# A change to a kernel

A Trainium2 kernel in raw Bass. Each change is traced through the code before it is run; then its result is given, and at the end why.

## The inputs

From the reference program:

~~~python
D_MODEL = 1024
BATCH = 1
SEQ = 256
DEPTH = 1
PLE_DIM = 256
EPS = 1e-6
GLA_HEADS = 4
GLA_DK = D_MODEL // 2 // GLA_HEADS
GLA_DV = D_MODEL // GLA_HEADS
GLA_RANK = 16
GLA_TAU = 16.0
GLA_CHUNK = 64
GLA_QK_W = GLA_HEADS * GLA_DK
GLA_V_W = GLA_HEADS * GLA_DV
ATT_GROUPS = ((128, 1), (512, 4), (2048, 16))
ATT_HEADS_PER_GROUP = 4
ATT_HEAD_DIM = 128
N_ATT_GROUPS = len(ATT_GROUPS)
N_ATT_HEADS = N_ATT_GROUPS * ATT_HEADS_PER_GROUP
ATT_W = ATT_HEADS_PER_GROUP * ATT_HEAD_DIM
ATT_BLOCK = 128
REL_BUCKETS = 32
REL_MAX_DIST = 2048
D_FF = 4 * D_MODEL
NEG_INF = -1e30
SPLIT_SIZES = (GLA_QK_W, GLA_QK_W, GLA_V_W, GLA_V_W, GLA_RANK,
               N_ATT_GROUPS * 3 * ATT_W, 2 * D_MODEL)
IN_COLS = sum(SPLIT_SIZES)
DEPTH_2 = 2
CHUNK = 64
N_MIXERS = 2
N_CONV_LAYERS = (DEPTH_2 + 1) // 2
N_MLA_LAYERS = DEPTH_2 // 2
D_FF_2 = 2816
FFN_RES_WEIGHT = 0.5
CONV_WIDTH = 31
N_HEADS = 8
QK_NOPE = 128
QK_ROPE = 64
V_HEAD = 128
Q_LORA = 512
KV_LORA = 256
Q_BLOCK = 128
def setup_inputs(seed=0):
    out = dict(first_inputs(seed))
    for name, value in second_inputs(seed + 1).items():
        if name != "x":
            out[name + "_2"] = value
    return out
def setup_inputs(seed=0):
    import zlib
    import numpy as np
    out = dict(_drawn_inputs(seed))
    spreads = {}
    factors = {'ln1': 3.483,
     'b_a': 3.555,
     'gla_gn': 7.559,
     'ln2': 3.054,
     'ln3': 54.508,
     'ffn_norm1_2': 5.117,
     'mix_norm_2': 4.343,
     'ffn_norm2_2': 5.973,
     'conv_norm_2': 4.15,
     'mla_q_norm_2': 8.0,
     'mla_kv_norm_2': 8.0,
     'final_norm_2': 8.084}
    for name, (base, spread) in spreads.items():
        noise = np.random.default_rng([zlib.crc32(name.encode()), seed]).standard_normal(out[name].shape)
        drawn = base * np.exp(spread * noise) if base else spread * noise
        out[name] = __import__('jax').numpy.asarray(drawn.astype(out[name].dtype))
    for name, factor in factors.items():
        out[name] = (out[name] * factor).astype(out[name].dtype)
    return out
~~~

## The kernel

This version passes the check below. Parts that the changes do not touch are left out, as marked.

~~~python
from contextlib import ExitStack
import numpy as np
import concourse.bass as bass
from concourse import mybir
F32 = mybir.dt.float32
F32R = mybir.dt.float32r
BF16 = mybir.dt.bfloat16
I32 = mybir.dt.int32
ACT = mybir.ActivationFunctionType
ALU = mybir.AluOpType
AX_X = mybir.AxisListType.X
P = 128
D = 1024
T = 256
NT = T // P
NC = D // P
# ... lines 17 to 19 left out
ROUND_AHEAD = 5
REST_AHEAD = 4
PLE = 256
GLA_H, GLA_DK, GLA_DV, GLA_RANK, GLA_CHUNK = 4, 128, 256, 16, 64
GLA_QK, GLA_V = GLA_H * GLA_DK, GLA_H * GLA_DV
ATT_GROUPS = ((128, 1), (512, 4), (2048, 16))
ATT_G, ATT_H, HD = 3, 4, 128
ATT_W = ATT_H * HD
REL_BUCKETS, REL_MAX_DIST = 32, 2048
NEG = -1e30
FF1, FF2 = 4 * D, 2816
CONV_W = 31
# ... lines 32 to 34 left out
BIAS_N = 384
# ... lines 36 to 39 left out
GAINS = (("ln1", 8), ("ln2", 8), ("ln3", 8), ("gla_gn", 8), ("ln_f", 8), ("ffn_norm1_2", 16),
         ("mix_norm_2", 16), ("ffn_norm2_2", 16), ("conv_norm_2", 8), ("mla_q_norm_2", 4),
         ("mla_kv_norm_2", 2), ("final_norm_2", 8))
GAIN_AT, _n = {}, 0
for _name, _c in GAINS:
    GAIN_AT[_name] = _n
    _n += _c
GAIN_N = _n
# ... lines 48 to 83 left out
    def __init__(self, name, src, groups, kns, moving, evac, layout="F", width=W, loop=None):
        self.name, self.src, self.groups, self.kns = name, src, groups, kns
# ... lines 86 to 97 left out
def program(nc, a, out):
    with ExitStack() as ctx:
        def sb(name, shape, dt=F32):
            return ctx.enter_context(nc.sbuf_tensor(name, shape, dt))
        def sem(name):
            return ctx.enter_context(nc.semaphore(name))
# ... lines 104 to 106 left out
        parts = sb("parts", [P, 32, 2, T], F32R)
        raw_guard = nc.sbuf_tensor("raw", [P, RING, 4, 2, W], F32)
        raw = raw_guard.__enter__()
        raw_guard.__exit__(None, None, None)
        wsplit = sb("wsplit", [P, RING, 4, 2, W], F32R)
        xa = sb("xa", [P, NC, 2, T], F32R)
        x = sb("x", [P, NC, T])
        extra = sb("extra", [P, 12, T])
        val = sb("val", [P, 2, T])
        t1 = sb("t1", [P, 2, T])
# ... lines 117 to 122 stand in the diff
        rstd2 = sb("rstd2", [P, T])
        root_tok = sb("root_tok", [P, NT])
        rstd_tok = sb("rstd_tok", [P, NT])
        ident = sb("ident", [P, P])
        ones = sb("ones", [P, P])
        tri = sb("tri", [P, P])
        flip = sb("flip", [P, P])
        gain = sb("gain", [P, GAIN_N])
        taps = sb("taps", [P, 2 * P])
        quad = sb("quad", [P, 32])
        ropec = sb("ropec", [P, 1 + P])
        cos = sb("cos", [P, T])
        sin = sb("sin", [P, T])
        consts = sb("consts", [P, 3])
        gain_both = sb("gain_both", [P, NC])
        gain_sq = sb("gain_sq", [P, NC])
        blast = sb("blast", [P, 16])
        mask = sb("mask", [1, 2, P], BF16)
        sbias = sb("sbias", [P, 2, ATT_G, T])
        logit = sb("logit", [P, 9 * P])
        probT = work[:, :, :].rearrange("p a b -> p (a b)")[:, 0:9 * P]
        wa2 = sbias[0:GLA_RANK + 1, 1, 0:2, :].rearrange("p a b -> p (a b)")
        ha = sbias[0:32, 1, 2, :]
        stat = sb("stat", [P, 24])
        gain_rows = logit[0:GAIN_N, 0:P]
        dw_rows = sbias[:, 0, 0, :]
        relrow = t1[0:REL_BUCKETS + 1, 0, 0:ATT_G * ATT_H]
        onehot = probT[0:REL_BUCKETS + 1, :]
        posi = t1[:, 1, :].bitcast(I32)
        bias_dram = nc.dram_tensor("bias_rows", (ATT_G, ATT_H, BIAS_N), F32, kind="Internal").ap()
        ps = ctx.enter_context(nc.psum_tensor("ps", [P, 2, 2, 512], F32))
        misc = ctx.enter_context(nc.psum_tensor("misc", [P, 4, 512], F32))
# ... lines 155 to 163 left out
        relout = flat(56, 5)[0:ATT_H, 0:ATT_G * BIAS_N]
        def rows(ap):
            return ap.rearrange("(k p) n -> p k n", p=P)
        def cols(ap, at=0, width=W):
# ... lines 168 to 179 left out
        w_in = a["w_in"][0]
# ... lines 181 to 255 left out
        after = {"w_out": "mlp1", "mlp2": "w_pg", "pw2": "ffn2_up0", "ffn1_down0": "pw1", "ffn2_down0": "ffn1_up1",
                 "ffn1_down1": "mla_a", "w_o": "ffn2_up1"}
# ... lines 258 to 276 left out
        def shift_copy(i, h, q):
            at = CONV_W - 1 - h
# ... lines 279 to 281 left out
        def softmax_places(ng, par):
            n, par = ng * P, par % 3
            at = par * 3 * P
# ... lines 285 to 294 left out
        s_rows = sem("s_rows")
        s_setup = sem("s_setup")
        s_x = sem("s_x")
        s_p = sem("s_p")
        s_rel = sem("s_rel")
        s_bias = [sem(f"s_bias{b}") for b in range(2)]
        s_out = sem("s_out")
        s_dw = sem("s_dw")
        pads_zero = sem("pads_zero")
        copied_act = sem("copied_act")
        copied_dve = sem("copied_dve")
        copied_pool = sem("copied_pool")
        conv_w_ready = sem("conv_w_ready")
        raw_landed = [sem(f"raw_landed{i}") for i in range(RING)]
        hi_done = sem("hi_done")
        lo_done = sem("lo_done")
        used = sem("used")
        val_done = sem("val_done")
        ready = sem("ready")
        gate_in = sem("gate_in")
        gate_out = sem("gate_out")
        new_x = sem("new_x")
        squared = sem("squared")
        summed = sem("summed")
        norm_sum = sem("norm_sum")
        norm_root = sem("norm_root")
# ... lines 321 to 326 stand in the diff
        s_pe = sem("s_pe")
        s_dv = sem("s_dv")
        s_ac = sem("s_ac")
        order = {"pe": {}, "dv": {}, "ac": {}}
        def name_steps(engine, names):
            for n in names:
# ... lines 333 to 350 stand in the diff
            e.wait_ge(s_pe, order["pe"][n])
        def dv_did(e, n):
            e.wait_ge(s_dv, order["dv"][n])
        def ac_did(e, n):
            e.wait_ge(s_ac, order["ac"][n])
        def locate(s):
            return blocks[s]
# ... lines 358 to 377 stand in the diff
                kn = p.kns[j]
                if p.evac[0] in ("swiglu", "glu"):
                    where = (lin(g // 2, per // 2, i), g % 2)
                else:
                    where = lin(g, per, i)
                pieces = p.src(where, p.k0[j], kn)
                for c, n, src in pieces:
                    sp.dma_start(raw[:, s0 % RING, 0:kn, 1, c:c + n], src).then_inc(raw_landed[s0 % RING], 16)
            for p in phases:
                for groups, turns in p.segments():
# ... lines 388 to 391 left out
                    else:
                        with sp.Fori(0, turns) as i:
# ... lines 394 to 396 left out
            dv_did(sp, "out")
            sp.dma_start(out[0].rearrange("(t p) n -> p t n", p=P),
                         flat(0, 8).rearrange("p (t n) -> p t n", t=NT)).then_inc(s_out, 16)
            sp.wait_ge(s_out, 16)
# ... lines 401 to 405 left out
        def _(pe):
            mm = nc.tensor.matmul
            def product_group(p, g, i, per, first):
# ... lines 409 to 412 left out
                for j, kn in enumerate(p.kns):
# ... lines 414 to 416 left out
                    for kk in range(kn):
                        k = p.k0[j] + kk
                        if first:
                            pe.wait_ge(ready, p.ready + k + 1)
# ... lines 421 to 435 left out
            def conv_sum(early):
# ... lines 437 to 442 left out
                for c in range(2):
                    last = mm(conv_ss, ones[:, :], acc[:, c, :] if early else sq[:, (q + 3) % 2, c, :],
# ... lines 445 to 447 left out
            def norm_sum_step(name, width=2, token=False):
# ... lines 449 to 452 left out
                for c in range(2):
                    last = mm(misc[:, 3, 0:T], ones[:, :], acc[:, c, :], start=(c == 0), stop=(c == 1),
                              skip_group_check=True)
                if token:
                    for t in range(NT):
                        for c in range(2):
                            last = mm(misc[:, 3, T + t:T + t + 1], acc[:, c, t * P:(t + 1) * P], ones[:, 0:1],
                                      start=False, stop=(c == 1), skip_group_check=True)
# ... lines 461 to 485 stand in the diff
                    pe.wait_ge(kept, 1)
                    for t in range(NT):
                        last = mm(misc[:, t, :], ha[0:GLA_RANK + 1, t * P:(t + 1) * P], wa2,
                                  start=True, stop=True)
                    last.then_inc(s_pe, 1)
                if k == "cum":
                    dv_did(pe, "log")
                    for h in range(GLA_H):
                        for t in range(NT):
                            last = mm(misc_flat[:, h * T + t * P:h * T + (t + 1) * P],
                                      flat(32, 4)[:, t * GLA_QK + h * P:t * GLA_QK + (h + 1) * P], tri[:, :],
                                      start=True, stop=True, skip_group_check=True)
                    last.then_inc(s_pe, 1)
                if k == "scores":
                    dv_did(pe, "gla_in")
                    for h in range(GLA_H):
                        for t in range(NT):
                            last = mm(misc_flat[:, (h * NT + t) * P:(h * NT + t + 1) * P],
                                      plain[:, 28 + h, t * P:(t + 1) * P], plain[:, h, t * P:(t + 1) * P],
                                      start=True, stop=True, skip_group_check=True)
                    last.then_inc(s_pe, 1)
# ... lines 507 to 510 left out
                    last.then_inc(s_pe, 1)
                if k in ("upd0", "upd2"):
                    ac_did(pe, "ktok")
                    dv_did(pe, "attn")
                    for n in range(2) if k == "upd0" else (2,):
# ... lines 516 to 518 left out
                        for h in range(GLA_H):
                            at = (n % 2) * 1024 + h * GLA_DV
# ... lines 521 to 524 left out
                        last.then_inc(s_pe, 1)
                if k == "o":
# ... lines 527 to 540 left out
                    last.then_inc(s_pe, 1)
                if k == "osum":
# ... lines 543 to 547 left out
                    last.then_inc(s_pe, 1)
            def attend(name, step, ng, qk, value, bias=None, par=0):
                l0, l1, p0, p1, _ = softmax_places(ng, par)
                if step == "qk":
# ... lines 552 to 564 left out
                    last.then_inc(s_pe, 1)
                if step == "pT":
# ... lines 567 to 571 left out
                    last.then_inc(s_pe, 1)
                if step == "pv":
# ... lines 574 to 583 left out
                    last.then_inc(s_pe, 1)
# ... lines 585 to 595 left out
            def conv_pair(i):
# ... lines 597 to 606 left out
                last.then_inc(s_pe, 1)
            def rope_turns():
                pe.wait_ge(kept, by["uq_rope"].kept0 + 2)
                for n in range(2):
# ... lines 611 to 613 left out
                    last.then_inc(s_pe, 1)
                mm(misc[:, 2, 0:T], ropec[:, 1:1 + P], plain[:, 6, :], start=True, stop=True).then_inc(s_pe, 1)
            def mla_head(h, step):
# ... lines 617 to 620 left out
                if step == "pv":
                    if h < 2:
                        pe.wait_ge(kept, by["ukv_v"].kept0 + 4)
                    else:
                        pe.wait_ge(ready, by["w_o"].ready + h - 1)
# ... lines 626 to 631 left out
            for p in phases:
                for groups, turns in p.segments():
# ... lines 634 to 638 left out
                    for g in groups:
                        if p.name == "ukv_v" and g < 3:
                            mla_head(g, "qk")
                        product_group(p, g, None, 0, g == 0)
                        if p.name == "mla_a" and g == 2:
                            norm_sum_step("cq")
                        if p.name == "ukv_nope" and g == 1:
                            rope_turns()
                        if g == 0 and p.name in norm_at:
# ... lines 648 to 653 stand in the diff
                            att_head(g // 2 - 1 if g else 3, "pv")
                        if p.name == "gates":
                            att_head(g // 2, "pT" if g % 2 else "qk")
                        if p.name == "w_pg" and g == 2:
                            pe.wait_ge(s_p, 16)
                            for k in range(2):
                                for t in range(NT):
                                    last = transpose_to(misc[:, 0, k * T + t * P:k * T + (t + 1) * P],
                                                        plain[:, 40 + t, k * P:(k + 1) * P])
                            last.then_inc(s_pe, 1)
                        if p.name == "w_pg" and g == 3:
                            pe.wait_ge(s_dw, 16 * 16)
                            for h in range(2):
                                last = transpose_to(misc[:, 1, h * P:(h + 1) * P], dw_rows[:, h * P:(h + 1) * P])
                            last.then_inc(s_pe, 1)
# ... lines 669 to 691 left out
            last.then_inc(s_pe, 1)
        @block.scalar
        def _(act):
            act_fn = nc.scalar.activation
            mine = [0]
            def step(ins):
                mine[0] += 1
                ins.then_inc(actq, 1)
                act.wait_ge(actq, mine[0])
            sides = [0]
            def settle():
                sides[0] += 1
                act.wait_ge(s_ac, sides[0])
            def round_block(p, g, j, s0, i):
                slot, kn = s0 % RING, p.kns[j]
                act.wait_ge(raw_landed[slot], lin(landed[s0], 16, i))
                nc.scalar.copy(wsplit[:, slot, 0:kn, 0, 0:p.width], raw[:, slot, 0:kn, 1, 0:p.width]
                               ).then_inc(hi_done, 1)
# ... lines 710 to 725 left out
            def square_pair(name, c, src):
                q = pairs[name][0] + c
                if name == "conv":
                    pe_did(act, f"conv{c}")
                else:
                    act.wait_ge(new_x, new_x_at[name] + (0 if name in SILENT else c + 1))
                if q >= 2:
                    act.wait_ge(summed, q - 1)
                if name == "ln_f":
                    for k in range(2):
                        last = act_fn(sq[:, q % 2, k, :], src[:, k, :], ACT.Square,
                                      scale=gain_sq[:, 2 * c + k:2 * c + k + 1])
                    last.then_inc(squared, 1)
                else:
                    act_fn(sq[:, q % 2, :, :], src, ACT.Square).then_inc(squared, 1)
            def norm_step(name, features=D, token=False):
# ... lines 742 to 746 left out
                if token:
                    last = act_fn(root_tok[:, :], misc[:, 3, T:T + NT], ACT.Sqrt, bias=consts[:, 0:1],
                                  scale=1.0 / features)
                last.then_inc(norm_root, 1)
            def evacuate(p, g, i, per):
                kind = p.evac[0]
                if kind == "func":
                    n = p.gate0 + g
                    act.wait_ge(gate_in, n + 1)
                    act_fn(units(p.evac[2] + 2 * g, 2), t1[:, :, :], p.evac[1]).then_inc(gate_out, 1)
# ... lines 757 to 765 left out
            def gla_step(k):
                if k == "z":
                    dv_did(act, "abs")
                    step(act_fn(flat(28, 4), flat(28, 4), ACT.Exp, scale=-1.0))
                    nc.scalar.activation(flat(28, 4), flat(28, 4), ACT.Ln, bias=1.0).then_inc(s_ac, 1)
                    settle()
                if k == "cum":
                    dv_did(act, "b")
                    act_fn(flat(40, 4), flat(36, 4), ACT.Exp)
                    act_fn(flat(44, 4), flat(36, 4), ACT.Exp, scale=-1.0).then_inc(s_ac, 1)
# ... lines 776 to 778 left out
                    act_fn(flat(48, 4), flat(48, 4), ACT.Exp).then_inc(s_ac, 1)
                    settle()
                if k == "scores":
                    pe_did(act, "koutT")
                    dv_did(act, "gla_in")
                    nc.scalar.copy(flat(40, 4), misc_flat[:, 1024:2048]).then_inc(s_ac, 1)
                    settle()
                if k == "o":
                    pe_did(act, "o")
                    nc.scalar.copy(flat(24, 8), misc_flat[:, :]).then_inc(s_ac, 1)
                    settle()
                if k == "osum":
                    pe_did(act, "osum")
                    act_fn(flat(8, 4), misc_flat[:, 0:1024], ACT.Sqrt, bias=consts[:, 0:1], scale=1.0 / GLA_DV
                           ).then_inc(s_ac, 1)
                    settle()
            def attend(name, ng, what, par=0):
                l0, l1, p0, p1, st = softmax_places(ng, par)
                if what == "exp":
                    dv_did(act, f"{name}.max")
                    o0, o1 = logit_banks(ng, par)
                    act_fn(l0, o0, ACT.Exp, bias=st[:, 2:3], accum_out=st[:, 4:5])
                    act_fn(l1, o1, ACT.Exp, bias=st[:, 3:4], accum_out=st[:, 5:6]).then_inc(s_ac, 1)
                    settle()
                if what == "pT":
                    pe_did(act, f"{name}.pT")
                    o0, o1 = probT_banks(ng, par)
# ... lines 806 to 820 stand in the diff
                        with act.Fori(0, turns) as i:
                            for g in groups:
                                for j in range(len(p.kns)):
                                    ahead(p, g, j, i)
                                evacuate(p, g, i, len(groups))
                        continue
                    for g in groups:
                        for j in range(len(p.kns)):
# ... lines 829 to 831 left out
                        if p.name == "w_pg" and g == 0:
                            dv_did(act, "lnf_gain")
                            act_fn(gain_sq[:, :], gain_sq[:, :], ACT.Sqrt, bias=consts[:, 0:1]).then_inc(s_ac, 1)
                            settle()
                        if p.name == "ffn1_up0" and g == 18:
                            norm_step("ffn1_up0")
                        if p.name == "gates" and g % 2 == 1:
                            attend(f"att{g // 2}", ATT_G, "exp")
                        if (p.name == "gates" and g % 2 == 0 and g) or (p.name == "y_gla" and g == 0):
                            attend(f"att{g // 2 - 1 if g else 3}", ATT_G, "pT")
                        if p.name == "pw1" and g in (2, 4, 6):
                            shift_copies(g // 2 - 1)
# ... lines 844 to 849 stand in the diff
                            attend(f"mla{g}", 1, "exp", g)
                        if p.name == "ffn1_up0" and g < 2:
                            for c in (2 * g, 2 * g + 1):
                                square_pair("ffn1_up0", c, x[:, 2 * c:2 * c + 2, :])
                        if p.name == "pw1" and g in (4, 6):
                            square_pair("conv", g // 2 - 2, misc[:, g // 2 - 2, :].rearrange("p (k t) -> p k t", k=2))
                if p.name == "pw1":
                    shift_copies(3)
                    for c in (2, 3):
                        square_pair("conv", c, misc[:, c, :].rearrange("p (k t) -> p k t", k=2))
                    norm_step("conv")
                    for i in range(4):
                        dv_did(act, f"convn{i}")
                        for c in (2 * i, 2 * i + 1):
                            at = GAIN_AT["conv_norm_2"] + c
                            last = act_fn(plain[:, c, :], plain[:, c, :], ACT.Silu, scale=gain[:, at:at + 1])
                        last.then_inc(s_ac, 1)
                        settle()
# ... lines 868 to 876 left out
        def _(v):
            vec = nc.vector
            TT, TS, STT = vec.tensor_tensor, vec.tensor_scalar, vec.scalar_tensor_tensor
            mine = [0]
            loop = [None, 0]
            halves = [0, 0]
            def step(ins):
                mine[0] += 1
                ins.then_inc(dve, 1)
                v.wait_ge(dve, lin(mine[0], loop[1], loop[0]))
            def done(name, ins):
                ins.then_inc(s_dv, 1)
                v.wait_ge(s_dv, order["dv"][name])
            def keep(p, g, ins):
                ins.then_inc(kept, 1)
                v.wait_ge(kept, p.kept0 + g + 1)
            def rest_block(p, g, j, s0, i):
                slot, kn = s0 % RING, p.kns[j]
                v.wait_ge(hi_done, lin(s0 + 1, RING, i))
                TT(wsplit[:, slot, 0:kn, 1, 0:p.width], raw[:, slot, 0:kn, 1, 0:p.width],
                   wsplit[:, slot, 0:kn, 0, 0:p.width].bitcast(F32), ALU.subtract).then_inc(lo_done, 1)
            def ahead(p, g, j, i):
                s = p.block(g, j) + REST_AHEAD
                if i is None:
                    if s < len(blocks):
                        rest_block(*locate(s), s, None)
                else:
# ... lines 904 to 916 stand in the diff
            def split(dst, src, n):
                step(vec.tensor_copy(dst[:, :, 0, :], src))
                TT(dst[:, :, 1, :], src, dst[:, :, 0, :].bitcast(F32), ALU.subtract).then_inc(ready, n)
                halves[0] += n
            def norm_step(name, dst=rstd, token=False):
                v.wait_ge(norm_root, norms[name] + 1)
                if token:
                    step(vec.reciprocal(rstd_tok[:, :], root_tok[:, :]))
                vec.reciprocal(dst[:, :], root[:, :]).then_inc(norm_read, 1)
                v.wait_ge(norm_read, norms[name] + 1)
            def evacuate(p, g, i, per):
                kind, nch, G = p.evac[0], p.width // P, p.group0 + g
                r2 = bcast(rstd[:, :], nch)
                total = ps[:, G % 2, 0:nch, 0:T]
                def taken():
                    v.sem_inc(val_done, 1)
                v.wait_ge(used, lin(p.block(g, len(p.kns) - 1) + 1, RING if i is not None else 0, i))
                after_split()
                if kind == "ha":
                    keep(p, g, TT(ha[0:GLA_RANK, :], total[0:GLA_RANK, 0, :], rstd[0:GLA_RANK, :], ALU.mult))
                    taken()
                if kind == "keep":
                    r = rstd2 if p.name in ("ukv_nope",) else rstd
                    scale = p.evac[2] if len(p.evac) > 2 else 1.0
# ... lines 941 to 943 left out
                if kind == "keep_sq":
                    name, c = ("cq" if g < 2 else "ckv"), g % 2
                    TT(units(2 * g, 2), total, r2, ALU.mult).then_inc(new_x, 1)
                    v.wait_ge(new_x, new_x_at[name] + c + 1)
# ... lines 948 to 950 left out
                if kind == "keep_tok":
                    for t in range(NT):
                        ins = TS(unit(p.evac[1] + 2 * g + t), total[:, t, :], rstd_tok[:, t:t + 1], None, ALU.mult)
                    keep(p, g, ins)
                    taken()
                if kind == "func":
# ... lines 957 to 959 left out
                    TT(t1[:, :, :], total, r2, ALU.mult).then_inc(gate_in, 1)
                    v.wait_ge(gate_in, n + 1)
                    taken()
                if kind in ("swiglu", "glu") and g % 2 == 0:
                    n = p.gate0 + g // 2
                    v.wait_ge(gate_out, lin(n, per // 2, i))
                    TT(t1[:, :, :], total, r2, ALU.mult).then_inc(gate_in, 1)
                    v.wait_ge(gate_in, lin(n + 1, per // 2, i))
                    taken()
                if kind in ("swiglu", "glu") and g % 2 == 1:
# ... lines 970 to 974 left out
                    if kind == "glu":
# ... lines 976 to 983 left out
                        for h, q in COPIES_DVE:
                            ins = vec.tensor_copy(*shift_copy(n, h, q))
                        ins.then_inc(copied_dve, 1)
# ... lines 987 to 1008 left out
                if kind == "resid":
                    xs = x[:, 2 * g:2 * g + 2, :]
                    if p.name == "mlp2" or "_down" in p.name:
# ... lines 1012 to 1015 left out
                        STT(xs, val[:, :, :], p.evac[1], xs, ALU.mult, ALU.add).then_inc(new_x, 1)
                        v.wait_ge(new_x, new_x_at[pair_of[p.name]] + g + 1)
                    else:
                        STT(xs, total, p.evac[1], xs, ALU.mult, ALU.add).then_inc(new_x, 1)
                        v.wait_ge(new_x, new_x_at[pair_of[p.name]] + g + 1)
# ... lines 1021 to 1023 left out
                if kind == "ple":
# ... lines 1025 to 1028 left out
                    TT(xs, xs, t2[:, :, :], ALU.add).then_inc(new_x, 1)
                    v.wait_ge(new_x, new_x_at[pair_of[p.name]] + g + 1)
                    split_gained(xa[:, 2 * g:2 * g + 2, :, :], xs, 2 * g, 2, gain_both)
            def scale_residual(c):
                at = GAIN_AT["ln_f"] + 2 * c
                for k in range(2):
                    ins = STT(x[:, 2 * c + k, :], x[:, 2 * c + k, :], gain[:, at + k:at + k + 1], rstd2[:, :],
                              ALU.mult, ALU.mult)
                done(f"lnf{c}", ins)
            def gla_step(k):
# ... lines 1039 to 1069 left out
                    done("st0", vec.tensor_copy(flat(52, 4), misc_flat[:, 0:1024]))
                if k == "upd2":
                    for n in (1, 2):
                        pe_did(v, f"upd{n}")
                        for h in range(GLA_H):
                            at = (n % 2) * 1024 + h * GLA_DV
                            ins = STT(plain[:, 52 + n * 4 + h, :], plain[:, 48 + n * 4 + h, :],
# ... lines 1077 to 1088 left out
                if k in ("og0", "og1"):
                    if k == "og0":
                        v.wait_ge(gate_out, by["hr"].gate0 + 4)
                    for c in range(4) if k == "og0" else range(4, NC):
                        at = GAIN_AT["gla_gn"] + c
                        ins = STT(unit(16 + c), unit(24 + c), gain[:, at:at + 1], unit(16 + c), ALU.mult, ALU.mult)
# ... lines 1095 to 1098 left out
            def attend(name, ng, what, dst=None, par=0):
# ... lines 1100 to 1106 left out
                if what == "norm":
# ... lines 1108 to 1110 left out
                    done(f"{name}.norm", TS(l1, l1, st[:, 1:2], None, ALU.mult))
                if what == "o":
                    pe_did(v, f"{name}.pv")
                    done(f"{name}.o", vec.tensor_copy(dst, misc[:, 3, 0:T]))
            def head_out(h):
                pe_did(v, f"mla{h}.pv")
                split(parts[:, h:h + 1, :, :], ps[:, 0, h % 2:h % 2 + 1, 0:T], 1)
            def rope():
                for n in range(2):
                    pe_did(v, f"rope_q{n}")
                    q = units(28 + 2 * n, 2)
                    step(TT(t1[:, :, :], misc[:, n, :].rearrange("p (k t) -> p k t", k=2), bcast(sin[:, :], 2),
                            ALU.mult))
                    step(TT(q, q, bcast(cos[:, :], 2), ALU.mult))
                    ins = TT(q, q, t1[:, :, :], ALU.add)
                    if n == 0:
                        step(ins)
                done("rope_q", ins)
                pe_did(v, "rope_k")
# ... lines 1130 to 1168 stand in the diff
                    split(parts[:, 18:22, :, :], units(20, 4), 4)
                if p.name == "pw1":
                    v.wait_ge(used, p.block0)
                for groups, turns in p.segments():
                    if turns is not None:
                        base, split0 = mine[0], halves[0]
                        halves[1] = {"relu2": 8, "swiglu": 4}[p.evac[0]]
                        per_turn = {"relu2": 3 * 4, "swiglu": 2 * 2}[p.evac[0]]
# ... lines 1177 to 1184 left out
                        assert halves[0] - split0 == halves[1]
                        halves[:] = [split0 + halves[1] * turns, 0]
                        loop[:] = [None, 0]
                        continue
                    for g in groups:
# ... lines 1190 to 1201 left out
                        if p.name == "w_pg" and g == 2:
                            pe_did(v, "pT")
                            done("ple_free", vec.tensor_copy(units(44, 2), misc[:, 0, :].rearrange(
                                "p (k t) -> p k t", k=2)))
                            split(parts[:, 16:18, :, :], units(44, 2), 2)
                        if p.name == "w_pg" and g == 3:
                            pe_did(v, "tapsT")
                            done("taps", vec.tensor_copy(taps[:, :], misc[:, 1, 0:2 * P]))
                        if p.name == "gates" and g % 2 == 1:
                            attend(f"att{g // 2}", ATT_G, "max")
                            attend(f"att{g // 2}", ATT_G, "norm")
                        if p.name == "ukv_v":
                            if g < 3:
                                attend(f"mla{g}", 1, "max", par=g)
                            if 1 <= g < 3:
                                attend(f"mla{g - 1}", 1, "norm", par=g - 1)
# ... lines 1218 to 1225 stand in the diff
                            if h == 3:
                                split(parts[:, 24:28, :, :], units(60, 4), 4)
                if p.name == "pw1":
                    norm_step("conv")
                    for i in range(5):
                        if i < 4:
                            done(f"convn{i}", TT(units(2 * i, 2), misc[:, i, :].rearrange("p (k t) -> p k t", k=2),
                                                 bcast(rstd[:, :], 2), ALU.mult))
                        if i:
                            ac_did(v, f"conv{i - 1}")
                            split(parts[:, 14 + 2 * i:16 + 2 * i, :, :], units(2 * i - 2, 2), 2)
# ... lines 1237 to 1248 left out
            for c in range(NC):
                at = GAIN_AT["final_norm_2"] + c
                ins = STT(plain[:, 8 + c, :], x[:, c, :], gain[:, at:at + 1], rstd[:, :], ALU.mult, ALU.mult)
            done("final", ins)
            pe_did(v, "outT")
            done("out", vec.tensor_copy(flat(0, 8), misc_flat[:, :]))
        @block.gpsimd
        def _(pl):
            gp = nc.gpsimd
            mine = [0]
            def step(ins):
                mine[0] += 1
                ins.then_inc(pool, 1)
                pl.wait_ge(pool, mine[0])
# ... lines 1263 to 1268 stand in the diff
            step(gp.memset(relrow[REL_BUCKETS:REL_BUCKETS + 1, :], 1.0))
            step(gp.memset(consts[:, 0:1], EPS))
            for n, value in ((0, 1.0), (1, NEG)):
                first = slice(0, MLA_CHUNK) if n == 0 else slice(MLA_CHUNK, P)
                step(gp.memset(mask[:, n, :], 0.0))
                step(gp.memset(mask[:, n, first], value))
            step(gp.memset(consts[:, 1:2], TWO_PI / 4))
            step(gp.memset(consts[:, 2:3], EPS * EPS))
# ... lines 1277 to 1285 left out
            gp.memset(ones[:, :], 1.0).then_inc(const_ready, 1)
            def shift_copies(n):
# ... lines 1288 to 1293 left out
                pl.wait_ge(copied_pool, n + 1)
# ... lines 1295 to 1299 left out
            for name, (q0, n) in pairs.items():
                if name == "mlp1":
# ... lines 1302 to 1304 left out
                    pl.wait_ge(s_rel, 16)
                    pe_did(pl, "z")
                    for h in range(ATT_H):
                        if h >= 2:
                            dv_did(pl, f"att{h - 2}.max")
                        src = bass.AP(bias_dram.tensor, h * BIAS_N,
                                      [[1, P], [ATT_H * BIAS_N, ATT_G], [1, T]])
                        pl.dma_start(sbias[:, h % 2, :, :], src).then_inc(s_bias[h % 2], 16)
# ... lines 1313 to 1325 left out
                if name == "conv":
                    pl.wait_ge(used, by["pw1"].block0)
# ... lines 1328 to 1331 left out
                    pl.wait_ge(pads_zero, 1)
# ... lines 1333 to 1335 left out
                    pl.wait_ge(conv_w_ready, NC)
                    shift_copies(1)
                if name == "ln_f":
                    pl.wait_ge(used, by["w_pg"].block0)
                    pl.dma_start(plain[:, 40:42, :], a["p"][0, 0].rearrange("(t p) n -> p t n", p=P)
                                 ).then_inc(s_p, 16)
                if norms[name] >= 1:
                    pl.wait_ge(norm_sum, norms[name])
                for c in range(n):
                    q = q0 + c
                    pl.wait_ge(squared, q + 1)
                    if name == "conv" and c == 3:
                        pl.wait_ge(norm_sum, norms[name] + 1)
                        pl.sem_inc(summed, 1)
                    elif c == 0:
                        gp.tensor_copy(acc[:, :, :], sq[:, q % 2, :, :]).then_inc(summed, 1)
                    else:
                        pl.wait_ge(summed, q)
                        gp.tensor_tensor(acc[:, :, :], acc[:, :, :], sq[:, q % 2, :, :], ALU.add).then_inc(summed, 1)
                    if name == "conv" and c < 2:
                        pl.wait_ge(summed, q + 1)
                        shift_copies(c + 2)
TWO_PI = 6.283185307179586
MAGIC = 12582912.0
PI_A = 6.28125
PI_B = float(np.float32(round((TWO_PI - PI_A) * 2 ** 18) / 2 ** 18))
PI_C = float(np.float32(TWO_PI - PI_A - PI_B))
# ... lines 1363 to 1385 left out
~~~

## The check

Each version is built for the chip and then run in the instruction-level simulator with its race detector on. The run must end, and the outputs must be finite and agree with the reference within bounds. A version can fail by a data race, a semaphore race, a deadlock, NaN or inf, wrong values, a read of memory that it has not written, or a refusal by the build. The simulator fills memory that was never written with NaN and refuses most reads of bytes that still belong to an earlier tile.

## Change 1, to the kernel above

~~~diff
--- before.py
+++ after.py
@@ -117,6 +117,7 @@
         work = sb("work", [P, 5, T])
         t2, gated = work[:, 0:2, :], work[:, 2:4, :]
         sq = sb("sq", [P, 2, 2, T])
+        gained = sb("gained", [P, 2, T])
         acc = sb("acc", [P, 2, T])
         root = sb("root", [P, T])
         rstd = sb("rstd", [P, T])
@@ -321,6 +322,7 @@
         norm_read = sem("norm_read")
         kept = sem("kept")
         const_ready = sem("const_ready")
+        ident_ready = sem("ident_ready")
         dve = sem("dve")
         actq = sem("actq")
         pool = sem("pool")
@@ -333,18 +335,18 @@
                 order[engine][n] = len(order[engine]) + 1
         def heads(*stages):
             return [f"mla{i - late}.{name}" for i in range(MLA_H + 4) for name, late in stages if 0 <= i - late < MLA_H]
-        name_steps("pe", ["gainT", "rel"] + [f"xT{c}" for c in range(4)]
-                   + ["z", "cum", "scores", "koutT", "upd0", "upd1", "upd2", "o", "osum", "att0.qk"]
+        name_steps("pe", ["gainT"] + [f"xT{c}" for c in range(4)]
+                   + ["rel", "z", "cum", "scores", "koutT", "upd0", "upd1", "upd2", "o", "osum", "att0.qk"]
                    + [n for h in range(3) for n in (f"att{h}.pT", f"att{h}.pv", f"att{h + 1}.qk")]
                    + ["att3.pT", "att3.pv", "pT", "tapsT", "conv0", "conv1", "conv2", "conv3", "rope_q0", "rope_q1", "rope_k"]
                    + heads(("qk", 0), ("pT", 2), ("pv", 3)) + ["outT"])
-        name_steps("dv", ["gain", "rel", "trig", "setup", "z", "abs", "log", "b", "blast", "gla_in", "attn"]
-                   + ["st0", "st1", "st2", "osq", "og"]
+        name_steps("dv", ["gain", "rel", "z", "abs", "log", "b", "blast", "gla_in", "attn"]
+                   + ["st0", "st1", "st2", "trig", "osq", "setup", "og"]
                    + [f"att{h}.{s}" for h in range(ATT_H) for s in ("max", "norm", "o")]
                    + ["lnf_gain", "ple_free", "taps", "lnf0", "lnf1", "lnf2", "lnf3", "glu0", "glu1", "glu2", "glu3"] + [f"convn{i}" for i in range(4)]
                    + ["rope_q", "rope_k"]
                    + heads(("max", 0), ("norm", 1)) + ["final", "out"])
-        name_steps("ac", ["trig", "log", "expb", "expd", "ktok", "o", "oroot"]
+        name_steps("ac", ["log", "expb", "expd", "ktok", "o", "trig", "oroot"]
                    + [f"att{h}.{s}" for h in range(ATT_H) for s in ("exp", "pT")]
                    + ["lnf_gain"] + ["conv0", "conv1", "conv2", "conv3"] + heads(("exp", 0), ("pT", 2)))
         def pe_did(e, n):
@@ -358,20 +360,8 @@
         block = ctx.enter_context(nc.Block())
         @block.sync
         def _(sp):
-            at = 0
-            for name, n in GAINS:
-                v = a[name]
-                v = v if len(v.shape) == 1 else v.rearrange("a n -> (a n)")
-                sp.dma_start(gain_rows[at:at + n, :], v.rearrange("(c p) -> c p", p=P)).then_inc(s_rows, 16)
-                at += n
             sp.dma_start(flat(0, 8).rearrange("p (t n) -> p t n", t=NT),
                          a["x"][0].rearrange("(t p) n -> p t n", p=P)).then_inc(s_x, 16)
-            sp.dma_start(ropec[:, :], a["rope_c"]).then_inc(s_setup, 16)
-            sp.dma_start(posi, a["positions_2"][0].partition_broadcast(P)).then_inc(s_setup, 16)
-            sp.dma_start(onehot, a["bias_c"].rearrange("b g j -> b (g j)")).then_inc(s_setup, 16)
-            sp.dma_start(relrow[0:REL_BUCKETS, :], a["rel_bias"]).then_inc(s_setup, 16)
-            sp.dma_start(wa2[0:GLA_RANK, :], a["w_a2"][0]).then_inc(s_setup, 16)
-            sp.dma_start(wa2[GLA_RANK:GLA_RANK + 1, :], a["b_a"]).then_inc(s_setup, 16)
             def load(p, g, j, s0, i, per):
                 if s0 >= RING:
                     sp.wait_ge(used, lin(s0 - RING + 1, RING, i))
@@ -461,25 +451,25 @@
                 last.then_inc(norm_sum, 1)
             def transpose_to(dst, src, n=P):
                 return nc.tensor.transpose(dst, src, ident[0:n, 0:n])
-            pe.wait_ge(const_ready, 1)
+            pe.wait_ge(ident_ready, 1)
             pe.wait_ge(s_rows, 16 * len(GAINS))
             transpose_to(ps[:, 0, 0, 0:GAIN_N], gain_rows, GAIN_N).then_inc(s_pe, 1)
-            pe.wait_ge(s_setup, 16 * 6)
-            for g in range(ATT_G):
-                last = mm(ps[0:ATT_H, 1, g % 2, 0:BIAS_N] if g < 2 else misc[0:ATT_H, 3, 0:BIAS_N],
-                          relrow[:, g * ATT_H:(g + 1) * ATT_H], onehot[:, g * BIAS_N:(g + 1) * BIAS_N],
-                          start=True, stop=True)
-            last.then_inc(s_pe, 1)
             pe.wait_ge(s_x, 16)
             xrow = flat(0, 8).rearrange("p (t n) -> p t n", t=NT)
             for q in range(4):
-                if q == 3:
-                    dv_did(pe, "rel")
                 for c in range(2):
                     for t in range(NT):
                         k = 2 * q + c
                         last = transpose_to(misc[:, q, c * T + t * P:c * T + (t + 1) * P],
                                             xrow[:, t, k * P:(k + 1) * P])
+                last.then_inc(s_pe, 1)
+            pe.wait_ge(const_ready, 1)
+            def relative_bias():
+                pe.wait_ge(s_setup, 16 * 6)
+                for g in range(ATT_G):
+                    last = mm(misc[0:ATT_H, g, 0:BIAS_N],
+                              relrow[:, g * ATT_H:(g + 1) * ATT_H], onehot[:, g * BIAS_N:(g + 1) * BIAS_N],
+                              start=True, stop=True)
                 last.then_inc(s_pe, 1)
             def gla_step(k):
                 if k == "z":
@@ -648,6 +638,8 @@
                             norm_sum_step(norm_at[p.name], token=p.name == "ha")
                         if p.name == "ffn1_up0" and g == 18:
                             norm_sum_step("ffn1_up0")
+                        if p.name == "gla_q" and g == 0:
+                            relative_bias()
                         if (p.name, g) in GLA_AT:
                             gla_step(GLA_AT[p.name, g])
                         if (p.name == "gates" and g % 2 == 0 and g) or (p.name == "y_gla" and g == 0):
@@ -806,15 +798,32 @@
                     nc.scalar.copy(p0, o0)
                     nc.scalar.copy(p1, o1).then_inc(s_ac, 1)
                     settle()
-            for s in range(ROUND_AHEAD):
-                round_block(*locate(s), s, None)
+            at = 0
+            for name, n in GAINS:
+                v = a[name]
+                v = v if len(v.shape) == 1 else v.rearrange("a n -> (a n)")
+                act.dma_start(gain_rows[at:at + n, :], v.rearrange("(c p) -> c p", p=P)).then_inc(s_rows, 16)
+                at += n
+            act.dma_start(wa2[0:GLA_RANK, :], a["w_a2"][0]).then_inc(s_setup, 16)
+            act.dma_start(wa2[GLA_RANK:GLA_RANK + 1, :], a["b_a"]).then_inc(s_setup, 16)
+            act.dma_start(relrow[0:REL_BUCKETS, :], a["rel_bias"]).then_inc(s_setup, 16)
+            act.dma_start(onehot, a["bias_c"].rearrange("b g j -> b (g j)")).then_inc(s_setup, 16)
+            act.dma_start(ropec[:, :], a["rope_c"]).then_inc(s_setup, 16)
+            act.dma_start(posi, a["positions_2"][0].partition_broadcast(P)).then_inc(s_setup, 16)
+            for c in range(4):
+                pe_did(act, f"xT{c}")
+                nc.scalar.copy(x[:, 2 * c:2 * c + 2, :], misc[:, c, :].rearrange("p (k t) -> p k t", k=2)
+                               ).then_inc(new_x, 1)
+            for c in range(4):
+                round_block(*locate(c), c, None)
+                square_pair("w_in", c, x[:, 2 * c:2 * c + 2, :])
+            round_block(*locate(4), 4, None)
             act.wait_ge(const_ready, 1)
-            for c in range(4):
-                square_pair("w_in", c, x[:, 2 * c:2 * c + 2, :])
-            dv_did(act, "trig")
-            act_fn(sin[:, :], root[:, :], ACT.Sin, scale=0.5)
-            act_fn(cos[:, :], rstd[:, :], ACT.Sin, scale=-0.5, bias=consts[:, 1:2]).then_inc(s_ac, 1)
-            settle()
+            def angles():
+                dv_did(act, "trig")
+                act_fn(sin[:, :], gained[:, 0, :], ACT.Sin, scale=0.5)
+                act_fn(cos[:, :], gained[:, 1, :], ACT.Sin, scale=-0.5, bias=consts[:, 1:2]).then_inc(s_ac, 1)
+                settle()
             for p in phases:
                 for groups, turns in p.segments():
                     if turns is not None:
@@ -844,6 +853,8 @@
                         evacuate(p, g, None, 0)
                         if (p.name, g) in GLA_AT:
                             gla_step(GLA_AT[p.name, g])
+                        if p.name == "att_k2" and g == 1:
+                            angles()
                         if p.name == "mla_a" and g == 2:
                             norm_step("cq", Q_LORA)
                         if p.name == "ukv_v" and g < 3:
@@ -904,13 +915,11 @@
                     o = g * len(p.kns) + j + REST_AHEAD
                     rest_block(p, o // len(p.kns), o % len(p.kns), s, i)
             def split_gained(dst, src, at, n, gain=gain):
+                after_split()
                 for c in range(n):
-                    ins = TS(dst[:, c, 0, :], src[:, c, :], gain[:, at + c:at + c + 1], None, ALU.mult)
+                    ins = TS(gained[:, c, :], src[:, c, :], gain[:, at + c:at + c + 1], None, ALU.mult)
                 step(ins)
-                for c in range(n):
-                    STT(dst[:, c, 1, :], src[:, c, :], gain[:, at + c:at + c + 1], dst[:, c, 0, :].bitcast(F32),
-                        ALU.mult, ALU.subtract).then_inc(ready, 1)
-                halves[0] += n
+                split(dst, gained[:, :, :], n)
             def after_split():
                 if halves[0]:
                     v.wait_ge(ready, lin(halves[0], halves[1], loop[0]))
@@ -1130,39 +1139,40 @@
                 step(TT(t1[:, 0, :], misc[:, 2, 0:T], sin[:, :], ALU.mult))
                 step(TT(plain[:, 6, :], plain[:, 6, :], cos[:, :], ALU.mult))
                 done("rope_k", TT(plain[:, 6, :], plain[:, 6, :], t1[:, 0, :], ALU.add))
-            v.wait_ge(const_ready, 1)
             pe_did(v, "gainT")
             done("gain", vec.tensor_copy(gain[:, :], ps[:, 0, 0, 0:GAIN_N]))
-            pe_did(v, "rel")
-            vec.tensor_copy(relout[:, 0:BIAS_N], ps[0:ATT_H, 1, 0, 0:BIAS_N])
-            vec.tensor_copy(relout[:, BIAS_N:2 * BIAS_N], ps[0:ATT_H, 1, 1, 0:BIAS_N])
-            done("rel", vec.tensor_copy(relout[:, 2 * BIAS_N:3 * BIAS_N], misc[0:ATT_H, 3, 0:BIAS_N]))
             for c in range(4):
-                pe_did(v, f"xT{c}")
-                vec.tensor_copy(x[:, 2 * c:2 * c + 2, :], misc[:, c, :].rearrange("p (k t) -> p k t", k=2)
-                                ).then_inc(new_x, 1)
                 v.wait_ge(new_x, c + 1)
-                split_gained(xa[:, 2 * c:2 * c + 2, :, :], x[:, 2 * c:2 * c + 2, :], GAIN_AT["ln1"] + 2 * c, 2)
-                if c == 0:
-                    for s in range(3):
+                split_gained(xa[:, 2 * c:2 * c + 2, :, :], x[:, 2 * c:2 * c + 2, :],
+                             GAIN_AT["ln1"] + 2 * c, 2)
+                if c == 1:
+                    for s in range(2):
                         rest_block(*locate(s), s, None)
-            for s in range(3, REST_AHEAD):
+            for s in range(2, REST_AHEAD):
                 rest_block(*locate(s), s, None)
-            ang, turn = val[:, 0, :], val[:, 1, :]
-            v.wait_ge(s_setup, 16 * 6)
-            step(vec.tensor_copy(ang, posi))
-            step(TS(ang, ang, ropec[:, 0:1], None, ALU.mult))
-            step(TS(turn, ang, 1.0 / TWO_PI, MAGIC, ALU.mult, ALU.add))
-            step(TS(turn, turn, MAGIC, None, ALU.subtract))
-            step(STT(ang, turn, -PI_A, ang, ALU.mult, ALU.add))
-            step(STT(ang, turn, -PI_B, ang, ALU.mult, ALU.add))
-            step(STT(root[:, :], turn, -PI_C, ang, ALU.mult, ALU.add))
-            done("trig", STT(rstd[:, :], root[:, :], -1.0, root[:, :], ALU.mult, ALU.max))
-            ac_did(v, "trig")
-            step(STT(turn, sin[:, :], 2.0, cos[:, :], ALU.mult, ALU.mult))
-            step(TT(ang, sin[:, :], sin[:, :], ALU.mult))
-            step(TS(cos[:, :], ang, -2.0, 1.0, ALU.mult, ALU.add))
-            done("setup", vec.tensor_copy(sin[:, :], turn))
+            def relative_bias():
+                pe_did(v, "rel")
+                for g in range(ATT_G):
+                    ins = vec.tensor_copy(relout[:, g * BIAS_N:(g + 1) * BIAS_N], misc[0:ATT_H, g, 0:BIAS_N])
+                done("rel", ins)
+            def angles():
+                ang, turn = val[:, 0, :], val[:, 1, :]
+                v.wait_ge(s_setup, 16 * 6)
+                step(vec.tensor_copy(ang, posi))
+                step(TS(ang, ang, ropec[:, 0:1], None, ALU.mult))
+                step(TS(turn, ang, 1.0 / TWO_PI, MAGIC, ALU.mult, ALU.add))
+                step(TS(turn, turn, MAGIC, None, ALU.subtract))
+                step(STT(ang, turn, -PI_A, ang, ALU.mult, ALU.add))
+                step(STT(ang, turn, -PI_B, ang, ALU.mult, ALU.add))
+                step(STT(gained[:, 0, :], turn, -PI_C, ang, ALU.mult, ALU.add))
+                done("trig", STT(gained[:, 1, :], gained[:, 0, :], -1.0, gained[:, 0, :], ALU.mult, ALU.max))
+            def sine_and_cosine():
+                ang, turn = val[:, 0, :], val[:, 1, :]
+                ac_did(v, "trig")
+                step(STT(turn, sin[:, :], 2.0, cos[:, :], ALU.mult, ALU.mult))
+                step(TT(ang, sin[:, :], sin[:, :], ALU.mult))
+                step(TS(cos[:, :], ang, -2.0, 1.0, ALU.mult, ALU.add))
+                done("setup", vec.tensor_copy(sin[:, :], turn))
             for p in phases:
                 if p.name == "y_gla":
                     split(parts[:, 12:16, :, :], units(16, 4), 4)
@@ -1218,8 +1228,14 @@
                         evacuate(p, g, None, 0)
                         if p.name == "ukv_nope" and g == 1:
                             rope()
+                        if p.name == "gla_q" and g == 0:
+                            relative_bias()
                         if (p.name, g) in GLA_AT:
                             gla_step(GLA_AT[p.name, g])
+                        if p.name == "att_k2" and g == 0:
+                            angles()
+                        if p.name == "att_v2" and g == 0:
+                            sine_and_cosine()
                         if (p.name == "gates" and g % 2 == 0 and g) or (p.name == "y_gla" and g == 0):
                             h = g // 2 - 1 if g else 3
                             attend(f"att{h}", ATT_G, "o", plain[:, 60 + h, :])
@@ -1263,6 +1279,7 @@
             step(gp.memset(ident[:, :], 0.0))
             step(gp.affine_select(out=ident[:, :], in_=ident[:, :], compare_op=ALU.not_equal, fill=1.0, base=0,
                                   pattern=[[-1, P]], channel_multiplier=1))
+            pl.sem_inc(ident_ready, 1)
             step(gp.memset(flip[:, :], 0.0))
             step(gp.affine_select(out=flip[:, :], in_=flip[:, :], compare_op=ALU.not_equal, fill=1.0,
                                   base=1 - P, pattern=[[1, P]], channel_multiplier=1))
~~~

### Trace

1. Hunks in order.
 - Buffers: `gained` [P,2,T] is added, 2048 bytes per partition.
 - Semaphore `ident_ready` is added.
 - Name lists: PE `rel` moves after `xT3`; DVE `trig` after `st2`, `setup` after `osq`; ACT `trig` after `o`.
 - SP loses 12 gain DMAs and 6 setup DMAs and keeps the x load.
 - PE start: waits `ident_ready`, transposes gains and x (misc banks 0-3), then waits `const_ready`. `relative_bias` now writes misc banks 0-2.
 - PE phase loop: `relative_bias()` after the `gla_q` g 0 product.
 - ACT start: issues the 18 DMAs, copies x out of misc, interleaves rounding and squares. `angles` becomes a function called at `att_k2` g 1.
 - DVE `split_gained`: goes through `gained` and `split`.
 - DVE start: loses its `const_ready` wait and the x copies. Three functions appear: `relative_bias` at `gla_q` 0, `angles` at `att_k2` 0, `sine_and_cosine` at `att_v2` 0.
 - Pool: `pl.sem_inc(ident_ready, 1)`.

2. `ident_ready`: it follows `step(gp.affine_select(...))`, and `step` waits `pool`. The increment therefore follows completion of the ident write on all cores. PE waits for it before the first transpose. Closed.

3. Start of PE. `gainT` sets s_pe=1, `xT0..3` set 2..5, matching the new list. The gain transpose writes ps bank [0,0]; the x transposes write misc 0..3, each for the first time. The removed `dv_did(pe, "rel")` guarded misc 3, which `rel` no longer uses. `ones` is first read in `norm_sum_step`, after `const_ready`. Closed.

4. ACT x copies: `pe_did(act, f"xT{c}")`, then `nc.scalar.copy(x[...], misc[:, c, :])` with new_x 1..4. DVE waits `new_x, c + 1` before reading x; `square_pair` also waits on new_x. Later DVE increments of new_x come after DVE has waited for 4, so no wait can be met by the wrong increment. The read is fp32 from PSUM, which is legal for ScalarE. Closed.

5. Can the start-up cycle? ACT copies all four x pairs, then runs round 0, square 0, round 1, square 1, round 2, square 2 (q=2 waits summed>=1), round 3, square 3 (summed>=2), round 4. Pool does `c == 0` after squared>=1 and needs no DVE. DVE after c=1 runs `rest_block` 0 and 1, needing hi_done 1 and 2; ACT reaches both before anything that needs DVE. Blocks 2 and 3 need hi_done 3 and 4, which follow squares 1 and 2. DVE x work needs gain (PE `gainT`, whose rows are DMAed by ACT before its first wait). No cycle.

6. ACT passes `const_ready` only after the squares. Square reads no `consts`. `norm_step` comes later. DVE without `const_ready`: its early reads, gain, x, raw and wsplit among them, include no Pool constant. Closed.

7. DMAs on ACT: plain copies, legal on HWDGE. s_rows reaches 12*16 and PE waits `16 * len(GAINS)`; s_setup reaches 96 and both waits ask for `16 * 6`. Only the full count is awaited, as the Trainium skill's DMA page demands. The memset of relrow row 32 and the DMA to rows 0-31 are disjoint; PE reads after const_ready and s_setup. wa2 is read by `z`, whose name follows `rel`, so the s_setup wait in `relative_bias` comes before it on PE.

8. `split_gained`: `TS(gained[:, c, :], ...)` twice, `step`, then `split(dst, gained[:, :, :], n)`. Every printed caller passes n=2, so shapes match. Is `gained` overwritten while the earlier subtract still reads it? `after_split()` waits ready for `halves[0]`; call 1 has 0 and skips, call 2 waits 2, call 4 waits 6. `split` adds n to ready and to `halves`. PE's `ready, p.ready + k + 1` is met with the pair completed together. fp32 gained = x*gain, high half rounded, low half the difference: the same sum as before. Closed.

9. `gained` as the angle buffer: `done("trig", STT(gained[:, 1, :], ...))`, ACT reads it after `dv_did(act, "trig")`, DVE waits `ac_did(v, "trig")` at `att_v2` 0. No residual phase should lie between. ACT gets to `angles` at `att_k2` g 1, after DVE's g 0. A DVE wait at `att_v2` 0 needs ACT through `att_k2` 1, and ACT there needs only rounding and trig. Whether GLA_AT puts `st2` before and `osq` between is in lines left out; the moved names fit such a schedule.

10. `relative_bias` on PE: misc 0-2 are written after the `gla_q` 0 product. Earlier readers are ACT's xT copies; PE waited ready 8, which follows new_x=4. Closed. DVE reads the banks after `pe_did(v, "rel")`.

11. Does the next writer of misc wait for DVE's reads? `z` prints `pe.wait_ge(kept, 1)` then `mm(misc[:, t, :], ...)`, t=0,1, with no `dv_did(pe, "rel")`. The order must come from the products between. DVE rounds the low half REST_AHEAD=4 blocks ahead. If a group has two blocks, the product three groups after `gla_q` 0 waits for a `lo_done` that DVE issues after `done("rel", ins)`. So `z` is safe at three groups or more after, and a race if nearer. GLA_AT is left out; this place remains open.

12. Lifetime of relrow, onehot and posi. relrow is t1 half 0, posi t1 half 1, onehot is work. The `func` evacuation writes `t1[:, :, :]`, so `hr` must come after `gla_q` 0 for relrow and after `att_k2` 0 for posi. The order of phases is left out. `og0` waits `gate_out, by["hr"].gate0 + 4` explicitly and `og` is listed after `setup`, which suits an `hr` late in the input projections, but does not prove it. The DVE writers of t1 after `rel` are ordered by `pe_did(v, "rel")` for relrow.

13. relout is `flat(56, 5)`; its DVE writes come at `gla_q` 0, Pool's DMA follows at `mlp1` in its list. `upd2` writes units 56-63 later. Nothing printed orders DVE after s_rel, but lines 1039-1069 are left out, and the earlier version needed the same wait since only its early start differed.

14. Space: +2048 bytes; RING, W and the allocation of one buffer, `plain`, are left out, so no total can be formed.

15. Weighing: the start-up rewiring closes at every printed point. The riskiest access is `z` writing misc 0-1 after `rel` (step 11), followed by the life of posi in t1 (step 12); both turn on the unprinted schedule. The names were moved with care to a definite place in it. The forecast is a pass, closed as far as printed by `done("rel", ins)` ahead of later `lo_done`; a race is the main alternative.

Verdict before the run: it passes the check (chance of passing: 62 in 100).

### Result

The version failed with a data race.

~~~text
PsumBankConflict: PSUM bank conflict (core 0): PE WRITE(misc) and the earlier DVE READ(misc) both use PSUM bank 4, partitions 0-31, and nothing orders them: the earlier instruction is DVE instruction #30 and engine PE is only synchronized with DVE instructions through #29.
Prior Instruction I-13685 : DVE TensorCopy wait:S[s_pe]>=6 out=[dt.float32@plain_set+14336:[[16384, 4], [1, 384]]] in=[dt.float32@misc_set:[[2048, 4], [1, 384]]] 
Current Instruction I-1424 :  PE Matmult wait:S[kept]>=1 out=[dt.float32@misc_set:[[2048, 128], [1, 512]]] in=[dt.float32@sbias_set+768:[[1536, 17], [1, 512]], dt.float32@sbias_set+1280:[[1536, 17], [1, 128]]] start_tensor_calc=True stop_tensor_calc=True tile_size=(32, 128) tile_position=(0, 0) 
~~~

## Trying a fix

Step 11 left this place open. PE's `z` matmul, waiting only `kept` >= 1, writes bank 4 (misc 0); DVE #30, the first `rel` copy (s_pe >= 6), reads it. PE is ordered only through DVE #29, so `z` needs `dv_did(pe, "rel")`, which also covers misc 1.

~~~diff
--- before.py
+++ after.py
@@ -475,4 +475,5 @@
                 if k == "z":
                     pe.wait_ge(kept, 1)
+                    dv_did(pe, "rel")
                     for t in range(NT):
                         last = mm(misc[:, t, :], ha[0:GLA_RANK + 1, t * P:(t + 1) * P], wa2,
~~~

`done("rel", ins)` counts the last of three in-order DVE copies, so the new wait orders the reads of misc 0 to 2 before `z`. DVE needs only PE's `rel`, which precedes `z` in the name list, so no cycle is expected. No count or space changes. The remaining risk is a hidden fault in the moved setup work: `posi` in t1, `onehot` in work, or `relout`, whose other users are partly left out. A pass is more likely than not. Chance of passing: 74 in 100.

The patched version passed the check.

The run confirms that ordering PE's `z` behind the `rel` copies removes the conflict and that no second fault shows; the patched version was not run on a chip. The patch cures the fault. It gives up any overlap of `z` with those copies and no part of the change. The forecast's "DVE needs only PE's `rel`" is too narrow: the DVE copies also follow the `gla_q` g 0 evacuation, which waits on `used`.

## Why change 1 failed

The rule that decides is on the Trainium skill's PSUM page: two engines must not touch one bank and quadrant at once, and here nothing orders them.

Before the change `rel` left misc 0 to 2 alone; its third product used misc 3, guarded by `if q == 3: dv_did(pe, "rel")`, which the change deletes.

A chip is exposed too: an overlap raises `PSUM_COLLISION` or corrupts the copied bias. Whether it would overlap there was not run.

The trace in hindsight. Step 11 found the exact pair and made its safety depend on a `lo_done` wait three groups later, a group size of two blocks and an unseen distance. Step 15 then called this "closed as far as printed by `done("rel", ins)` ahead of later `lo_done`", although step 11 had left it open. An overwrite of misc whose one printed wait is on an earlier event deserved a race forecast. The printed code pointed there, though `GLA_AT`, which sets how many products lie between, is left out: the removed `dv_did(pe, "rel")` was the only printed PE wait on that name, and the new order list puts `z` directly after `rel`.

Step 3 is right that misc 3 no longer needs the removed wait, but the new banks need one of their own, which only step 11 looked for. The doubts of steps 12 and 13 did not appear in the patched version's result.

To carry over. When a change moves a product into PSUM banks that a later step reuses, find the wait, or the chain of waits, by which the next PE writer of those banks follows the other engine's copy out; a wait on an earlier event of that engine, or a deleted wait tied to the old bank, does not cover it.
